# Recurrent mixer, output projection, layer norm and grouped top-2 expert layer

A Trainium2 kernel in raw Bass, and a series of changes to it. Each change is traced through the code, then its result is given.

The mixer walks four channel groups over five chunks of 416 tokens, splitting each fp32 operand into high and low parts on the scalar and vector engines for three-term matmuls, and stores its results to `y_scr`. During the middle groups `fill` zeroes blocks of `xs_scr`, `g_scr` and `o_scr` by DMA from `zero`, a view of `x_raw`, counted on `s_zo`. The projection then takes 17 token tiles through two PSUM accumulators `ps_m`, adds the residual, normalises, routes each token to two of sixteen experts and scatters rows into `xs_scr`. The expert phase runs planned 128-row steps that alternate `ps_h[0]` and `ps_h[1]`, and a last phase gathers two rows per token and normalises. Each engine runs its own stream, and counted semaphores order accesses between engines and DMA queues.

## The inputs

The reference program's inputs, by name, type and shape:

~~~text
x_prompt: float32 [1, 2048, 1024]
x_sample: float32 [1, 32, 1024]
state_conv_a: float32 [1, 1, 2, 512]
state_conv_b: float32 [1, 1, 3, 512]
state_lru_h: float32 [1, 1, 512]
ln1_g: float32 [1, 1024]
ln1_b: float32 [1, 1024]
w_in: float32 [1, 1024, 2560]
conv_a_w: float32 [1, 3, 512]
conv_b_w: float32 [1, 4, 512]
conv_b_bias: float32 [1, 512]
lru_wa: float32 [1, 8, 64, 64]
lru_ba: float32 [1, 512]
lru_wx: float32 [1, 8, 64, 64]
lru_bx: float32 [1, 512]
lru_lambda: float32 [1, 512]
w_out: float32 [1, 1024, 1024]
ln2_g: float32 [1, 1024]
ln2_b: float32 [1, 1024]
w_router_group: float32 [1, 1024, 4]
w_router_expert: float32 [1, 1024, 16]
moe_w1: float32 [1, 16, 1024, 256]
moe_w3: float32 [1, 16, 1024, 256]
moe_w2: float32 [1, 16, 256, 1024]
~~~

## The kernel

This version passes the check below. Parts that the changes do not touch are left out, as marked.

~~~python
from contextlib import ExitStack
import concourse.bass as bass
from concourse import mybir
F32 = mybir.dt.float32
F32R = mybir.dt.float32r
I32 = mybir.dt.int32
ALU = mybir.AluOpType
ACT = mybir.ActivationFunctionType
AX = mybir.AxisListType
P = 128
D = 1024
KT = D // P
SEQ, DEC = 2048, 32
TOK = SEQ + DEC
CHUNK = 416
NCH = TOK // CHUNK
HEAD = SEQ - (NCH - 1) * CHUNK
GAP = 3
EXT = HEAD + GAP + DEC
LRU_N = EXT + 1
GROUPS = 4
MT = 5
WP = MT + 1
XP = KT // 2
NT = -(-TOK // P)
TAIL = TOK - (NT - 1) * P
ROWS = NT * P
NG, NE_G, NE = 4, 4, 16
FE = 256
FT = FE // P
TOPK = 2
STEPS = (TOPK * TOK + NE * P) // P
NR = NG + NE
ALPHA = 2.0 ** 0.25
LN_EPS = 1e-5
GELU_A, GELU_B = 0.7978845608028654, 0.7978845608028654 * 0.044715
CAP = TOK
XS = 4
FEWEST = -(-TOPK * TOK // P)
NRING = 8
GROUPED = [(t, 2) for t in range(0, NT - 3, 2)] + [(NT - 3, 1), (NT - 2, 2)]
(CA0, CA1, CA2, CB0, CB1, CB2, CB3, CBIAS, RBIAS, IBIAS, LAM, HA0, HA1, HB0, HB1, HB2, HPREV, NCOL) = range(18)
SA_P, SB_P, SA_S, SB_S, SH_P, SH_S, NST = 0, 2, 5, 7, 10, 11, 12
C_ID, C_TRI, C_ONE, C_IO = 0, P, 2 * P, 3 * P
C_DEC = 4 * P
C_THR, C_TOK, C_VAL, C_INV = (C_DEC + NG + NT * i for i in range(4))
C_SEG = C_INV + NT
NSMALL = C_SEG - C_DEC
C_PAD = C_SEG + NT * NE
NCONST = C_PAD + 1
class Mixer:
    pass
def mixer(nc, ctx, x_t, w_in, w_lru, w_out, chan, y_scr, states, x_rows, wreg, x_raw, xs_scr, g_scr, o_scr):
    def sb(name, shape, dt=F32):
        return ctx.enter_context(nc.sbuf_tensor(name, shape, dt))
    def sem(name):
        return ctx.enter_context(nc.semaphore(name))
    shapes = ("x_hi", [P, KT, TOK]), ("x_lo", [P, KT, TOK])
    with ExitStack() as own:
        x_hi, x_lo = (own.enter_context(nc.sbuf_tensor(n, shape, F32R)) for n, shape in shapes)
# ... lines 61 to 66 left out
    vb = sb("vb", [P, 3 + EXT + 2])
    u = sb("u", [P, 2 + EXT + 1])
    xc = sb("xc", [P, LRU_N])
    xc_hi = sb("xc_hi", [P, LRU_N], F32R)
    xc_lo = sb("xc_lo", [P, LRU_N], F32R)
    ya = sb("ya", [P, EXT + 1])
    gel = sb("gel", [P, CHUNK])
    yb = sb("yb", [P, LRU_N])
    a_t = sb("a_t", [P, LRU_N])
    b_t = sb("b_t", [P, LRU_N])
    i_t = sb("i_t", [P, LRU_N])
    h_carry = sb("h_carry", [P, 1])
    stash = sb("stash", [P, GROUPS, NST])
    sp4 = sb("sp4", [P, GROUPS])
    nsp4 = sb("nsp4", [P, GROUPS])
    hrb = sb("hrb", [P, GROUPS])
    hib = sb("hib", [P, GROUPS])
    sp_t = sb("sp_t", [P, 8, GROUPS])
    zero = x_raw[:].rearrange("p a b c -> p (a b c)")[:, 0:D]
    ps_vb_c = ctx.enter_context(nc.psum_tensor("ps_vb_c", [P, 2, 512], F32))
    ps_va_b = ctx.enter_context(nc.psum_tensor("ps_va_b", [P, 2, 512], F32))
    ps_r_i = ctx.enter_context(nc.psum_tensor("ps_r_i", [P, 2, 512], F32))
    ps_g = ctx.enter_context(nc.psum_tensor("ps_g", [P, 512], F32))
    ps_vb, ps_c, ps_va, ps_b, ps_r, ps_i = (t[:, i] for t in (ps_vb_c, ps_va_b, ps_r_i) for i in range(2))
    ps = [ps_vb, ps_c, ps_va, ps_b, ps_g]
    wo_hi, wo_lo = x_hi[:, :, 0:D], x_lo[:, :, 0:D]
    tile_at = lambda t, base: [t[:, :, base + i * P:base + (i + 1) * P] for i in range(2)]
    y_hi, y_lo = tile_at(x_hi, D), tile_at(x_lo, D)
    y_raw = tile_at(x_hi_p, D + 2 * P)
    x1_t = tile_at(x_lo_p, D + 2 * P)
    squares, wr = x_lo_p[:, 0:3, D + 4 * P:D + 5 * P], x_hi_p[:, :, D + 4 * P:D + 4 * P + NR]
    row = lambda t, i: t[:, i].rearrange("p k n -> p (k n)")
    ring = [row(t, i) for t in (w_hi_p, w_lo_p) for i in range(NRING // 2)]
    ln_g, ln_b = row(w_hi_p, 4), row(w_lo_p, 4)
    assert D + 5 * P <= (NCH - 1) * CHUNK and XP * 2 == KT and MT == 5 and P * KT == D
    s_w0 = sem("s_w0")
    s_yraw = [sem(f"s_yraw{i}") for i in range(2)]
# ... lines 104 to 137 left out
    s_st_out = sem("s_st_out")
    s_zero, s_zo = sem("s_zero"), sem("s_zo")
    def segs(last):
        return [(0, 0, HEAD), (HEAD, HEAD + GAP, DEC)] if last else [(0, 0, CHUNK)]
    W_OUT = GROUPS * WP
    READ = (GROUPS - 1) * NCH + NCH - 2
# ... lines 144 to 163 left out
    def mix_sync(sp):
        def load_x(c, pieces):
            for n in pieces:
                if not (isinstance(c, int) and c == 0 and n < 2):
                    sp.wait_ge(s_xlo, c * XP + (n - 1))
                sp.dma_start(x_raw[:, n % 2], x_t[:, 2 * n:2 * n + 2, bass.ds(c * CHUNK, CHUNK)]).then_inc(s_xraw[n % 2], 16)
        def store_y(j, c, last):
            q = j * NCH + c
            for src, s_ready, s_out, half in ((ya, s_ya, s_ya_out, 0), (yb, s_yb, s_yb_out, GROUPS)):
                sp.wait_ge(s_ready, q + 1)
                row = y_scr[bass.ds(j + half, 1)].rearrange("o p t -> p (o t)")
                if last:
                    sp.dma_start(row[:, SEQ - HEAD:SEQ], src[:, 0:HEAD]).then_inc(s_out, 16)
                    sp.dma_start(row[:, SEQ:TOK], src[:, HEAD + GAP:EXT]).then_inc(s_out, 16)
                else:
                    sp.dma_start(row[:, bass.ds(c * CHUNK, CHUNK)], src[:, 0:CHUNK]).then_inc(s_out, 16)
        sp.dma_start(w_raw[:, 0], w_in[0]).then_inc(s_w0, 16)
        early, late = range(XP // 2), range(XP // 2, XP)
        for c in range(2):
            load_x(c, range(XP))
        load_x(2, early)
        with sp.Fori(0, NCH - 3) as c:
            store_y(0, c, False)
            load_x(c + 2, late)
            load_x(c + 3, early)
        store_y(0, NCH - 3, False)
        load_x(NCH - 1, late)
        store_y(0, NCH - 2, False)
        store_y(0, NCH - 1, True)
        with sp.Fori(1, GROUPS - 1) as j:
            with sp.Fori(0, NCH - 1) as c:
                store_y(j, c, False)
            store_y(j, NCH - 1, True)
        with sp.Fori(0, NCH - 1) as c:
            store_y(GROUPS - 1, c, False)
        stored = 16 * (GROUPS * (NCH + 1) - 2)
        sp.wait_ge(s_ya_out, stored)
        sp.wait_ge(s_yb_out, stored)
        sp.wait_ge(s_mm[MT - 1], READ + 1)
        for t in range(2):
            sp.dma_start(y_raw[t], y_scr[:, :, t * P:t * P + P].rearrange("k p t -> p k t")).then_inc(s_yraw[t], 16)
        for t in range(2):
            sp.wait_ge(s_mm[t], GROUPS * NCH)
            sp.dma_start(ring[t], x_rows[t * P:t * P + P, :]).then_inc(s_x[t], 16)
        store_y(GROUPS - 1, NCH - 1, True)
        sp.wait_ge(s_st, GROUPS)
        sp.dma_start(states, stash[:]).then_inc(s_st_out, 16)
        sp.wait_ge(s_ya_out, 16 * GROUPS * (NCH + 1))
# ... lines 212 to 246 left out
    def raw_piece(i):
        return (w_raw[:, i % 2], w_hi[:, i], w_lo[:, i]) if i < MT else (w_raw[:, i % 2, 0:2], l_hi[:], l_lo[:])
    def mix_scalar(act):
        def split_w(j, i):
            raw, hi, _ = raw_piece(i)
            if isinstance(j, int) and j == 0 and i == 0:
                act.wait_ge(s_w0, 16)
            else:
                act.wait_ge(s_wraw[i % 2], 16 * (j * (WP // 2) + (i // 2 + i % 2)))
            act.wait_ge(s_mm[i] if i < MT else s_ri, j * NCH)
            act.activation(hi, raw, ACT.Copy).then_inc(s_whi, 1)
        def split_w_out(k):
            if k < KT:
                act.wait_ge(s_wraw[k % 2], 16 * (W_OUT // 2 + (k // 2 + k % 2)))
                act.wait_ge(s_mm[MT - 1], READ)
                act.activation(wo_hi[:, k], w_raw[:, k % 2].rearrange("p k n -> p (k n)"), ACT.Copy).then_inc(s_whi, 1)
            elif k < KT + 2:
                act.wait_ge(s_yraw[k - KT], 16)
                act.activation(y_hi[k - KT], y_raw[k - KT], ACT.Copy).then_inc(s_yhi, 1)
        def split_x(c, n):
            act.wait_ge(s_xraw[n % 2], 16 * (c * (XP // 2) + (n // 2 + 1)))
            act.activation(x_hi[:, 2 * n:2 * n + 2, bass.ds(c * CHUNK, CHUNK)], x_raw[:, n % 2], ACT.Copy).then_inc(s_xhi, 1)
        def step(j, c, last, split):
            q = j * NCH + c
# ... lines 271 to 321 left out
        def first(i):
            if i < 3:
                split_w(0, 3 + i)
            if i in (2, 3):
                for n in range(XP // 2):
                    split_x(1, (i - 2) * (XP // 2) + n)
            if i == 3:
                act.wait_ge(s_sp, 1)
                act.activation(sp_t[:, 1], sp_t[:, 0], ACT.Exp, scale=-1.0).then_inc(s_spe, 1)
            if i == 4:
                act.wait_ge(s_sp, 15)
        step(0, 0, False, first)
        with act.Fori(1, NCH - 1) as c:
            step(0, c, False, lambda i: split_x(c + 1, i) if i < XP else None)
        step(0, NCH - 1, True, lambda i: split_w(1, i))
        def fill(q):
            act.wait_ge(s_zero, 1)
            for i in range(2):
                for rows in (xs_scr[bass.ds((q * 2 + i) * CAP, P), :], o_scr[bass.ds((q * 2 + i) * P + (STEPS - NE) * P, P), :]):
                    act.dma_start(rows, zero).then_inc(s_zo, 16)
                act.dma_start(g_scr[bass.ds((q * 2 + i) * CAP, P), :], zero[:, 0:1]).then_inc(s_zo, 16)
        with act.Fori(1, GROUPS - 1) as j:
            with act.Fori(0, NCH - 1) as c:
                fill((j - 1) * (NCH - 1) + c)
                step(j, c, False, None)
            step(j, NCH - 1, True, lambda i: split_w(j + 1, i))
        assert (GROUPS - 2) * (NCH - 1) * 2 == NE and STEPS - NE < FEWEST
        def last_splits(i):
            for k in ((4, 5), (6,), (7,), (8, 9), (), ())[i]:
                split_w_out(k)
        with act.Fori(0, NCH - 2) as c:
            step(GROUPS - 1, c, False, None)
        step(GROUPS - 1, NCH - 2, False, lambda i: split_w_out(i) if i < XP else None)
        step(GROUPS - 1, NCH - 1, True, last_splits)
    def mix_vector(dve):
        def split_w(j, i):
            raw, hi, lo = raw_piece(i)
            dve.wait_ge(s_whi, j * WP + (i + 1))
            dve.tensor_tensor(lo, raw, hi.bitcast(F32), ALU.subtract).then_inc(s_wlo, 1)
        def split_w_out(k):
            if k < KT:
                dve.wait_ge(s_whi, W_OUT + (k + 1))
                dve.tensor_tensor(wo_lo[:, k], w_raw[:, k % 2].rearrange("p k n -> p (k n)"),
                                  wo_hi[:, k].bitcast(F32), ALU.subtract).then_inc(s_wlo, 1)
            elif k < KT + 2:
                dve.wait_ge(s_yhi, k - KT + 1)
                dve.tensor_tensor(y_lo[k - KT], y_raw[k - KT], y_hi[k - KT].bitcast(F32), ALU.subtract).then_inc(s_ylo, 1)
        def split_x(c, n):
            dve.wait_ge(s_xhi, c * XP + (n + 1))
            at = bass.ds(c * CHUNK, CHUNK)
            dve.tensor_tensor(x_lo[:, 2 * n:2 * n + 2, at], x_raw[:, n % 2],
                              x_hi[:, 2 * n:2 * n + 2, at].bitcast(F32), ALU.subtract).then_inc(s_xlo, 1)
        def step(j, c, last, split):
# ... lines 375 to 512 left out
        def first(i):
            if i < 3:
                split_w(0, 3 + i)
            if i in (2, 3):
                for n in range(XP // 2):
                    split_x(1, (i - 2) * (XP // 2) + n)
            if i == 3:
                softplus()
# ... lines 521 to 523 left out
        step(0, NCH - 1, True, lambda i: split_w(1, i))
        dve.memset(zero, 0.0).then_inc(s_zero, 1)
        with dve.Fori(1, GROUPS - 1) as j:
            with dve.Fori(0, NCH - 1) as c:
                step(j, c, False, None)
            step(j, NCH - 1, True, lambda i: split_w(j + 1, i))
        def last_splits(i):
            for k in ((4, 5), (6,), (7,), (8, 9), (), ())[i]:
                split_w_out(k)
# ... lines 533 to 545 left out
class Router:
    def __init__(self, nc, ctx, logits, hot, place, small, xs_scr, g_scr, ring):
        def sb(name, shape, dt=F32):
            return ctx.enter_context(nc.sbuf_tensor(name, shape, dt))
        def sem(name):
            return ctx.enter_context(nc.semaphore(name))
# ... lines 552 to 572 left out
    def then(self, dve, ins):
        self.count += 1
        ins.then_inc(self.s_dve, 1)
        dve.wait_ge(self.s_dve, self.count)
    def assign(self, dve, n):
# ... lines 578 to 584 left out
        def first_max(out, diff):
            then(dve.scalar_tensor_tensor(out=q4, in0=diff, scalar=0.0, in1=dec, op0=ALU.is_ge, op1=ALU.mult))
            then(dve.tensor_reduce(mx, q4, AX.X, ALU.max))
            then(dve.tensor_tensor(out, q4, bc(mx), ALU.is_equal))
# ... lines 589 to 610 left out
        for c, oh in enumerate((oh0, oh1)):
            then(dve.tensor_tensor(self.hot[:, c, g].rearrange("p t (g e) -> p t g e", g=NG), goh_b,
                                   oh.unsqueeze(2).broadcast_to((P, m, NG, NE_G)), ALU.mult))
        dve.tensor_tensor(self.both[:, 0:m], self.hot[:, 0, g], self.hot[:, 1, g], ALU.add).then_inc(self.s_asg, 1)
    def gate_exp(self, act, n):
        m = GROUPED[n][1]
        act.wait_ge(self.s_m2, n + 1)
        if n:
            act.wait_ge(self.s_wts, n)
        act.activation(self.gex[:, 0:m], self.dif[:, 0:m], ACT.Exp).then_inc(self.s_exp, 1)
    def counts(self, pe, n, bank, before, ones):
        m = GROUPED[n][1]
        pe.wait_ge(self.s_asg, n + 1)
        if n:
            pe.wait_ge(self.s_read, n)
        rhs = self.both[:, 0:m].rearrange("p t e -> p (t e)")
        pe.matmul(bank[:, 0:m * NE], before, rhs, start=True, stop=True)
        pe.matmul(bank[:, 2 * NE:(2 + m) * NE], ones, rhs, start=True, stop=True).then_inc(self.s_cnt, 1)
    def places(self, dve, n, bank):
        t0, m = GROUPED[n]
# ... lines 631 to 651 left out
    def scatter(self, pool, n):
        t0, m = GROUPED[n]
        pool.wait_ge(self.s_sl, n + 1)
        todo = [(t, TAIL if t == NT - 1 else P, c) for t in range(t0, t0 + m) for c in range(TOPK)]
        for t, rows, c in todo:
            pool.indirect_dma_start(self.xs_scr, bass.IndirectOffsetOnAxis(self.sli[0:rows, t, c:c + 1], 0),
                                    self.ring[t % NRING][0:rows], None).then_inc(self.s_sc[n % 4], 16)
        pool.wait_ge(self.s_wts, n + 1)
        for t, rows, c in todo:
            pool.indirect_dma_start(self.g_scr, bass.IndirectOffsetOnAxis(self.sli[0:rows, t, c:c + 1], 0),
                                    self.wts[0:rows, t, c:c + 1], None).then_inc(self.s_gs, 16)
    def landed(self, n):
        return 16 * TOPK * sum(GROUPED[i][1] for i in range(n % 4, n + 1, 4))
def mix_project_phase(nc, x_t, w_in, w_lru, chan, y_scr, states, x_rows, w_out, w_router, ln, consts_in,
                      xs_scr, g_scr, o_scr, logits, small, wreg, x_raw, rt):
    with ExitStack() as ctx:
        mx = mixer(nc, ctx, x_t, w_in, w_lru, w_out, chan, y_scr, states, x_rows, wreg, x_raw, xs_scr, g_scr, o_scr)
        mix_sync, mix_gpsimd, mix_tensor, mix_scalar, mix_vector = mx.engines
        STEPS_MIX = GROUPS * NCH
        LAST = len(GROUPED) - 1
        def sb(name, shape, dt=F32):
            return ctx.enter_context(nc.sbuf_tensor(name, shape, dt))
        def sem(name):
            return ctx.enter_context(nc.semaphore(name))
        squares, wr, ring = mx.squares, mx.wr, mx.ring
        ident, before, ones = (squares[:, i] for i in range(3))
        wo_hi, wo_lo, y_hi, y_lo, y_raw, x1_t = mx.wo_hi, mx.wo_lo, mx.y_hi, mx.y_lo, mx.y_raw, mx.x1_t
        ln_g, ln_b = mx.ln_g, mx.ln_b
        stats = sb("stats", [P, 2, 2, 6])
# ... lines 681 to 683 left out
        eps = sb("eps", [P, 1])
        ps_m = [mx.banks[i][:].rearrange("p b n -> p (b n)") for i in range(2)]
        ps_t = mx.banks[2][:].rearrange("p b (k n) -> p (b k) n", n=P)
        ps_c = mx.banks[3]
        ps_l = ctx.enter_context(nc.psum_tensor("ps_l", [P, 512], F32))
# ... lines 689 to 693 left out
        s_m = sem("s_pm")
        s_s = sem("s_s")
        s_bn, s_mv = sem("s_bn"), sem("s_mv")
        s_std, s_rstd = sem("s_std"), sem("s_rstd")
# ... lines 698 to 701 left out
        def ends_at(t):
            return [n for n, (t0, m) in enumerate(GROUPED) if t0 + m - 1 == t]
        @block.gpsimd
        def _(pool):
            mix_gpsimd(pool)
            pool.wait_ge(mx.s_mm[MT - 1], STEPS_MIX - 1)
            pool.dma_start(squares, consts_in[:, C_ID:C_ID + 3 * P].rearrange("p (a n) -> p a n", n=P)).then_inc(s_c, 16)
            pool.dma_start(wr, w_router).then_inc(s_c, 16)
            pool.dma_start(small[:], consts_in[:, C_DEC:C_SEG]).then_inc(s_sm, 16)
# ... lines 711 to 713 left out
            pool.dma_start(ln_b, ln[:, 1]).then_inc(s_ln, 16)
            pool.wait_ge(mx.s_zo, 3 * NE * 16)
            for n in range(LAST - 1):
                rt.scatter(pool, n)
# ... lines 718 to 736 left out
        def _(pe):
            def project(t, ks):
                par = t % 2
                for k in ks:
                    if k == 0:
                        pe.wait_ge(s_ylo, t + 1)
                        if t >= 2:
                            pe.wait_ge(s_s, t - 1)
                        else:
                            for read in ((mx.s_vb, mx.s_c), (mx.s_u, mx.s_ya))[par]:
                                pe.wait_ge(read, STEPS_MIX)
                    if t == 0:
                        pe.wait_ge(mx.s_wlo, GROUPS * WP + k + 1)
                    for n, (y, w) in enumerate(((y_hi, wo_hi), (y_hi, wo_lo), (y_lo, wo_hi))):
                        for f in range(2):
                            mm = pe.matmul(ps_m[par][:, f * 512:f * 512 + 512], y[par][:, k], w[:, k, f * 512:f * 512 + 512],
                                           start=(k == 0 and n == 0), stop=(k == KT - 1 and n == 2))
                if ks[-1] == KT - 1:
                    mm.then_inc(s_m, 1)
            def turn(t):
                pe.wait_ge(s_x1, t + 1)
                if t == 0:
                    pe.wait_ge(mx.s_thi, STEPS_MIX)
                    pe.wait_ge(s_c, 32)
                else:
                    pe.wait_ge(s_x1t, t)
                for k in range(KT):
                    mm = pe.transpose(ps_t[:, k], ring[t % NRING][:, k * P:(k + 1) * P], ident)
                mm.then_inc(s_tr, 1)
            def route(t):
                pe.wait_ge(s_x1t, t + 1)
                pe.wait_ge(s_lo, t + 1)
                for k in range(KT):
                    mm = pe.matmul(ps_l[:, 0:NR], x1_t[t % 2][:, k], wr[:, k], start=(k == 0), stop=(k == KT - 1))
                mm.then_inc(s_l, 1)
            mix_tensor(pe)
            early, late = list(range(KT - 2)), list(range(KT - 2, KT))
            for t in range(NT):
                project(t, early)
                if t >= 1:
                    turn(t - 1)
                for n in ends_at(t - 2):
                    if n == 0:
                        pe.wait_ge(mx.s_gel, STEPS_MIX)
                    rt.counts(pe, n, ps_c, before, ones)
                project(t, late)
                if t >= 1:
                    route(t - 1)
            turn(NT - 1)
            route(NT - 1)
        @block.scalar
        def _(act):
            mix_scalar(act)
            for t in range(NT):
                par = t % 2
                if t + 2 < NT:
                    act.wait_ge(s_yraw[par], (t // 2 + 1) * 16 + 16)
                    act.wait_ge(s_m, t + 1)
                    act.activation(y_hi[par], y_raw[par], ACT.Copy).then_inc(s_yhi, 1)
                act.wait_ge(s_mv, t + 1)
                act.activation(std[:, par:par + 1], mv[:, par, 1:2], ACT.Sqrt, bias=eps[:]).then_inc(s_std, 1)
                act.wait_ge(s_tr, t + 1)
                if t >= 2:
                    act.wait_ge(s_l, t - 1)
                act.activation(x1_t[par], ps_t, ACT.Copy).then_inc(s_x1t, 1)
                for n in ends_at(t - 1):
                    rt.gate_exp(act, n)
        @block.vector
        def _(dve):
            def logits_out(t):
                dve.wait_ge(s_l, t + 1)
                dve.tensor_copy(logits[:, t], ps_l[:, 0:NR]).then_inc(s_lo, 1)
            dve.memset(eps[:], LN_EPS).then_inc(s_lo, 1)
            mix_vector(dve)
            dve.wait_ge(s_sm, 32)
            rt.then(dve, dve.tensor_scalar(rt.start[:], rt.start[:], float(CAP), None, ALU.mult))
            rt.then(dve, dve.tensor_copy(rt.run[:], rt.start[:]))
            dve.wait_ge(s_ln, 32)
            dve.wait_ge(mx.s_zo, 3 * NE * 16)
            for t in range(NT):
                par, v = t % 2, ring[t % NRING]
                dve.wait_ge(s_m, t + 1)
                dve.wait_ge(s_x[t % 4], 16 * (t // 4) + 16)
                for f in range(2):
                    c = slice(f * 512, f * 512 + 512)
                    ins = dve.scalar_tensor_tensor(out=v[:, c], in0=v[:, c], scalar=ALPHA, in1=ps_m[par][:, c],
                                                   op0=ALU.mult, op1=ALU.add)
                ins.then_inc(s_s, 1)
                dve.wait_ge(s_s, t + 1)
                for f in range(2):
                    ins = dve.bn_stats(stats[:, par, f], v[:, f * 512:f * 512 + 512])
                ins.then_inc(s_bn, 1)
                dve.wait_ge(s_bn, t + 1)
                dve.bn_aggr(mv[:, par], stats[:, par]).then_inc(s_mv, 1)
                if t == NT - 3:
                    dve.wait_ge(s_ylo, NT - 2)
                    dve.memset(y_raw[0], 0.0).then_inc(s_pad, 1)
                if t + 2 < NT:
                    dve.wait_ge(s_yhi, t + 3)
                    dve.tensor_tensor(y_lo[par], y_raw[par], y_hi[par].bitcast(F32), ALU.subtract).then_inc(s_ylo, 1)
                dve.wait_ge(s_mv, t + 1)
                dve.scalar_tensor_tensor(out=v, in0=v, scalar=mv[:, par, 0:1], in1=ln_g,
# ... lines 839 to 853 left out
class ExpertWeights:
    def __init__(self, nc, ctx):
        def sb(name, shape, dt=F32):
            return ctx.enter_context(nc.sbuf_tensor(name, shape, dt))
        def sem(name):
            return ctx.enter_context(nc.semaphore(name))
# ... lines 860 to 868 left out
    def half(self, tensor, at, i):
        return tensor[:, at, i * (KT // 2):(i + 1) * (KT // 2)].rearrange("p o k n -> p (o k) n")
    def raw_half(self, i):
        return self.w13_raw[:, i * (KT // 2):(i + 1) * (KT // 2)]
    def hi13(self, act, n, at):
        for i in range(2):
            act.wait_ge(self.s_r13[i], n * 16 + 16)
            act.activation(self.half(self.w13_hi, at, i), self.raw_half(i), ACT.Copy).then_inc(self.s_13hi, 1)
    def lo13(self, eng, n, at, halves=(0, 1)):
        for i in halves:
            eng.wait_ge(self.s_13hi, n * 2 + (i + 1))
            eng.tensor_tensor(self.half(self.w13_lo, at, i), self.raw_half(i),
                              self.half(self.w13_hi, at, i).bitcast(F32), ALU.subtract).then_inc(self.s_13lo, 1)
    def hi2(self, act, n, at):
        act.wait_ge(self.s_r2, n * 16 + 16)
        act.activation(self.w2_hi[:, at].rearrange("p o k n -> p (o k) n"), self.w2_raw[:], ACT.Copy).then_inc(self.s_2hi, 1)
    def lo2(self, eng, n, at):
        eng.wait_ge(self.s_2hi, n + 1)
        eng.tensor_tensor(self.w2_lo[:, at].rearrange("p o k n -> p (o k) n"), self.w2_raw[:],
                          self.w2_hi[:, at].rearrange("p o k n -> p (o k) n").bitcast(F32),
                          ALU.subtract).then_inc(self.s_2lo, 1)
def moe_phase(nc, rt, xs_scr, g_scr, o_scr, w13, w2, ln, consts_in, wreg, sfin):
    with ExitStack() as ctx:
        def sb(name, shape, dt=F32):
            return ctx.enter_context(nc.sbuf_tensor(name, shape, dt))
        def sem(name):
            return ctx.enter_context(nc.semaphore(name))
        ew = ExpertWeights(nc, ctx)
        w13_hi, w13_lo, w2_hi, w2_lo = ew.w13_hi, ew.w13_lo, ew.w2_hi, ew.w2_lo
        s_13lo, s_2lo = ew.s_13lo, ew.s_2lo
        rows = lambda t, a, b: t[:, a:b].rearrange("p a k n -> p a (k n)")
        xr, xg, out = rows(wreg[2], 0, XS), rows(wreg[3], 0, 2), rows(wreg[3], 2, 4)
        gate = sb("gate", [P, XS])
        consts = sb("consts_sb", [P, NCONST])
        plan = sb("plan", [1, 3, STEPS + 2], I32)
        xt_hi = sb("xt_hi", [P, 2, KT, P], F32R)
        xt_lo = sb("xt_lo", [P, 2, KT, P], F32R)
# ... lines 906 to 919 left out
        ps_x = ctx.enter_context(nc.psum_tensor("ps_x", [P, KT, P], F32))
        ps_h = [ctx.enter_context(nc.psum_tensor(f"ps_h{i}", [P, 2 * FE], F32)) for i in range(2)]
        ps_ht = ctx.enter_context(nc.psum_tensor("ps_ht", [P, 4, P], F32))
        ps_o = [ctx.enter_context(nc.psum_tensor(f"ps_o{i}", [P, 512], F32)) for i in range(2)]
        ps_c = ctx.enter_context(nc.psum_tensor("ps_cnt2", [P, 512], F32))
# ... lines 925 to 934 left out
        LAST = len(GROUPED) - 1
        def steps(eng, emit):
            eng.wait_ge(s_plan, 1)
            pairs = eng.value_load(plan[0:1, 0, STEPS + 1:STEPS + 2], min_val=0, max_val=(STEPS - NE) // 2) + NE // 2
            emit(0, 0, 0, 2)
            emit(1, 1, 0, 2)
            with eng.Fori(1, STEPS // 2 - 1) as h:
                with eng.If(h < pairs - 1):
                    emit(h * 2, 0, h, 2)
                    emit(h * 2 + 1, 1, h, 2)
            emit(pairs * 2 - 2, 0, pairs - 1, 1)
            emit(pairs * 2 - 1, 1, pairs - 1, 0)
            return pairs * 2 - 1, pairs - 1
        def count(eng, value):
            return value if isinstance(value, int) else eng.compute_val(value)
        def early(s, n):
            return isinstance(s, int) and s < n
        def slot(par, h):
            return bass.ds((h % 2) * 2 + par, 1)
        def flat(ap):
            return ap.rearrange("p o n -> p (o n)")
        @block.sync
        def _(sp):
            def load(s, par):
                row = sp.value_load(plan[0:1, 1, bass.ds(s, 1)], min_val=0, max_val=NE * CAP - P)
                read = count(sp, s - 1)
                if not early(s, 2):
                    sp.wait_ge(s_xr, read)
                    sp.wait_ge(s_tx, read)
                sp.dma_start(xg[:, par], xs_scr[bass.ds(row, P), :]).then_inc(s_xg[par], 16)
                return row
            def load_gate(s, par, h, row):
                there, free = count(sp, h * 16), count(sp, s - (XS - 1))
                if not early(s, 2):
                    sp.wait_ge(s_g[par], there)
                if not early(s, XS):
                    sp.wait_ge(s_ev, free)
                sp.dma_start(gate[:, slot(par, h)], g_scr[bass.ds(row, P), :]).then_inc(s_g[par], 16)
            def store(s, par):
                sp.wait_ge(s_ev, s + 1)
                sp.dma_start(o_scr[bass.ds(s * P, P), :], out[:, par]).then_inc(s_st[par], 16)
            def step(s, par, h, left):
                if left == 2:
                    row = load(s + 3, 1 - par)
                if not early(s, 1):
                    store(s - 1, 1 - par)
                if left == 2:
                    load_gate(s + 3, 1 - par, h + 1 + par, row)
            sp.dma_start(consts[:], consts_in).then_inc(s_con, 16)
            sp.wait_ge(s_plan, 1)
            for n in range(LAST - 3, LAST + 1):
# ... lines 986 to 1001 left out
            def load(e, half=None):
                raw, src, done = (ew.w2_raw[:], w2, ew.s_r2) if half is None else (ew.raw_half(half), w13, ew.s_r13[half])
                at = slice(0, None) if half is None else slice(half * (KT // 2), (half + 1) * (KT // 2))
                src = src[e][:, at] if isinstance(e, int) else src[bass.ds(e, 1), :, at].rearrange("o p k n -> p (o k) n")
                pool.dma_start(raw, src).then_inc(done, 16)
# ... lines 1007 to 1030 left out
        def _(pe):
            def turn(s, par, h):
                pe.wait_ge(s_xg[par], h * 16 + 16)
                pe.wait_ge(s_xlo, s)
                for k in range(KT):
                    mm = pe.transpose(ps_x[:, k], xg[:, par, k * P:(k + 1) * P], consts[:, C_ID:C_ID + P])
                mm.then_inc(s_tx, 1)
            def output(s, expert):
                at = expert % 2
                pe.wait_ge(s_hlo, s + 1)
                pe.wait_ge(s_2lo, expert + 1)
                pe.wait_ge(s_ev, s)
                for k in range(FT):
                    for n, (x, w) in enumerate(((ht_hi, w2_hi), (ht_hi, w2_lo), (ht_lo, w2_hi))):
                        for f in range(2):
                            mm = pe.matmul(ps_o[f][:], x[:, k],
                                           w[:, bass.ds(at, 1), k, f * 512:f * 512 + 512].rearrange("p o n -> p (o n)"),
                                           start=(k == 0 and n == 0), stop=(k == FT - 1 and n == 2))
                mm.then_inc(s_o, 1)
            def step(s, par, h, left):
# ... lines 1051 to 1058 left out
                for k in range(KT):
                    for n, (x, w) in enumerate(((xt_hi, w13_hi), (xt_hi, w13_lo), (xt_lo, w13_hi))):
                        mm = pe.matmul(ps_h[par][:], x[:, par, k], w[:, bass.ds(at, 1), k].rearrange("p o n -> p (o n)"),
                                       start=(k == 0 and n == 0), stop=(k == KT - 1 and n == 2))
                mm.then_inc(s_h, 1)
                if not early(s, 1):
                    output(s - 1, pe.value_load(plan[0:1, 0, bass.ds(s - 1, 1)], min_val=0, max_val=NE - 1))
                pe.wait_ge(s_hid, s + 1)
                for k in range(FT):
                    mm = pe.transpose(ps_ht[:, k], hid[:, k * P:(k + 1) * P], consts[:, C_ID:C_ID + P])
                mm.then_inc(s_th, 1)
            pe.wait_ge(s_con, 16)
            rt.counts(pe, LAST, ps_c, consts[:, C_TRI:C_TRI + P], consts[:, C_ONE:C_ONE + P])
            pe.wait_ge(s_vals, 1)
            pe.wait_ge(rt.s_read, LAST + 1)
            for i in range(3):
                mm = pe.matmul(ps_c[0:1, 128 + i * (STEPS + 1):128 + (i + 1) * (STEPS + 1)], vals[:, i:i + 1],
                               consts[:, C_ID:C_ID + STEPS + 1], start=True, stop=True)
            mm.then_inc(s_pp, 1)
            turn(0, 0, 0)
            last, _ = steps(pe, step)
            output(last, pe.value_load(plan[0:1, 0, bass.ds(last, 1)], min_val=0, max_val=NE - 1))
        @block.scalar
        def _(act):
            def h_hi(s):
                act.wait_ge(s_th, s + 1)
                act.activation(ht_hi[:], ps_ht[:, 0:FT], ACT.Copy).then_inc(s_hhi, 1)
            def x_hi(s, par):
                act.wait_ge(s_tx, s + 1)
                if not early(s, 2):
                    act.wait_ge(s_h, s - 1)
                act.activation(xt_hi[:, par], ps_x[:], ACT.Copy).then_inc(s_xhi, 1)
            def residual(s, par, h):
                act.wait_ge(s_xg[par], h * 16 + 16)
                if not early(s, XS):
                    act.wait_ge(s_ev, s - (XS - 1))
                act.activation(flat(xr[:, slot(par, h)]), xg[:, par], ACT.Copy, scale=ALPHA / 2).then_inc(s_xr, 1)
            def step(s, par, h, left):
# ... lines 1097 to 1107 left out
                act.wait_ge(s_hid, s)
                act.activation(sil[:], ps_h[par][:, 0:FE], ACT.Silu).then_inc(s_sil, 1)
                with act.If(split):
                    if not early(s, 1):
# ... lines 1112 to 1123 left out
        def _(dve):
            def then(ins):
                rt.then(dve, ins)
            def h_lo(s):
                dve.wait_ge(s_hhi, s + 1)
                dve.tensor_tensor(ht_lo[:], ps_ht[:, 0:FT], ht_hi[:].bitcast(F32), ALU.subtract).then_inc(s_hlo, 1)
            def x_lo(s, par):
                dve.wait_ge(s_xhi, s + 1)
                dve.tensor_tensor(xt_lo[:, par], ps_x[:], xt_hi[:, par].bitcast(F32), ALU.subtract).then_inc(s_xlo, 1)
            def evict(s, par, h):
                dve.wait_ge(s_o, s + 1)
                dve.wait_ge(s_xr, s + 1)
                if not early(s, 2):
                    dve.wait_ge(s_st[par], h * 16)
                for f in range(2):
                    c = slice(f * 512, f * 512 + 512)
                    ins = dve.tensor_tensor(out[:, par, c], ps_o[f][:], flat(xr[:, slot(par, h), c]), ALU.add)
                ins.then_inc(s_ev, 1)
            def step(s, par, h, left):
# ... lines 1143 to 1154 left out
                dve.scalar_tensor_tensor(out=hid[:], in0=sil[:], scalar=gate[:, slot(par, h)],
                                         in1=ps_h[par][:, FE:2 * FE], op0=ALU.mult, op1=ALU.mult).then_inc(s_hid, 1)
                with dve.If(split):
                    ew.lo13(dve, expert + 1, at, (1,))
# ... lines 1159 to 1164 left out
            def plan_steps():
# ... lines 1166 to 1172 left out
                dve.tensor_tensor(step_of[:, 0:NE - 1], back[:, 1:NE], back[:, 0:NE - 1], ALU.subtract)
                then(dve.tensor_tensor_scan(ecum, consts[:, C_ONE:C_ONE + NE], ntile, 0.0, ALU.mult, ALU.add))
                dve.tensor_scalar(pairs[:, 0:1], ecum[0:1, NE - 1:NE], float(1 - NE), None, ALU.add)
                then(dve.tensor_scalar(past[:], ecum[:, 0:NE - 1], tok1, None, ALU.is_lt))
# ... lines 1177 to 1186 left out
                then(dve.scalar_tensor_tensor(out=scol[:, 5:6], in0=scol[:, 1:2], scalar=back[:, 0:1], in1=scol[:, 3:4],
                                              op0=ALU.add, op1=ALU.min))
                dve.scalar_tensor_tensor(out=vals[:, 1:2], in0=vals[:, 0:1], scalar=float(CAP), in1=scol[:, 5:6],
                                         op0=ALU.mult, op1=ALU.add).then_inc(s_vals, 1)
                dve.wait_ge(s_pp, 1)
                dve.tensor_copy(plan[:, :, 0:STEPS + 1],
                                ps_c[0:1, 128:128 + 3 * (STEPS + 1)].rearrange("p (a s) -> p a s", a=3))
                dve.tensor_scalar(plan[:, 0, STEPS + 1:STEPS + 2], pairs[:, 0:1], 1, None, ALU.logical_shift_right).then_inc(s_plan, 1)
            def slots():
                then(dve.tensor_tensor(base, ecum, ntile, ALU.subtract))
# ... lines 1197 to 1200 left out
                then(dve.tensor_tensor(fix, up, back, ALU.subtract))
                bt = lambda ap: ap.unsqueeze(1).broadcast_to((P, NT, NE))
                then(dve.tensor_tensor(big[:], rt.place[:], bt(thr), ALU.is_ge))
                then(dve.tensor_tensor(big[:], big[:], bt(fix), ALU.mult))
# ... lines 1205 to 1221 left out
def finish_phase(nc, o_scr, y_out, wreg, ln, sfin):
    with ExitStack() as ctx:
        def sb(name, shape, dt=F32):
            return ctx.enter_context(nc.sbuf_tensor(name, shape, dt))
        def sem(name):
            return ctx.enter_context(nc.semaphore(name))
# ... lines 1228 to 1241 left out
        def _(pool):
            for t in range(NT):
                n = P if t < NT - 1 else TAIL
                for c, to in enumerate((v, v1)):
                    pool.indirect_dma_start(to[0:n, t], None, o_scr,
                                            bass.IndirectOffsetOnAxis(sfin[0:n, c, t:t + 1], 0)).then_inc(s_in[t], 16)
        @block.sync
        def _(sp):
            sp.dma_start(ln2[:], ln[:, 2:4]).then_inc(s_ln, 16)
            for t in range(NT):
                n = P if t < NT - 1 else TAIL
                sp.wait_ge(s_y, t + 1)
                sp.dma_start(y_out[t * P:t * P + n, :], v[0:n, t]).then_inc(s_out, 16)
            sp.wait_ge(s_out, 16 * NT)
        @block.scalar
        def _(act):
            for t in range(NT):
                n = P if t < NT - 1 else TAIL
                act.wait_ge(s_mv, t + 1)
                act.activation(std[0:n, t:t + 1], mv[0:n, t, 1:2], ACT.Sqrt, bias=eps[0:n]).then_inc(s_std, 1)
        @block.vector
        def _(dve):
            def norm(t):
                n = P if t < NT - 1 else TAIL
                dve.wait_ge(s_std, t + 1)
                dve.reciprocal(rstd[0:n, t:t + 1], std[0:n, t:t + 1]).then_inc(s_rstd, 1)
                dve.scalar_tensor_tensor(out=v[0:n, t], in0=v[0:n, t], scalar=mv[0:n, t, 0:1], in1=ln2[0:n, 0],
                                         op0=ALU.subtract, op1=ALU.mult).then_inc(s_xg, 1)
                dve.wait_ge(s_rstd, t + 1)
                dve.wait_ge(s_xg, t + 1)
                dve.scalar_tensor_tensor(out=v[0:n, t], in0=v[0:n, t], scalar=rstd[0:n, t:t + 1], in1=ln2[0:n, 1],
                                         op0=ALU.mult, op1=ALU.add).then_inc(s_y, 1)
# ... lines 1274 to 1288 left out
def program(nc, x_t, x_rows, w_in, w_lru, chan, w_out, w_router, ln, w13, w2, consts_in, y_out, states):
    y_scr = nc.dram_tensor("y_scr", (KT, P, ROWS), F32, kind="Internal").ap()
    xs_scr = nc.dram_tensor("xs_scr", (NE * CAP, D), F32, kind="Internal").ap()
    g_scr = nc.dram_tensor("g_scr", (NE * CAP, 1), F32, kind="Internal").ap()
    o_scr = nc.dram_tensor("o_scr", (STEPS * P, D), F32, kind="Internal").ap()
    with ExitStack() as ctx:
        x_raw = ctx.enter_context(nc.sbuf_tensor("x_raw", [P, 2, 2, CHUNK], F32))
# ... lines 1296 to 1300 left out
        small = ctx.enter_context(nc.sbuf_tensor("small", [P, NSMALL], F32))
        sfin = ctx.enter_context(nc.sbuf_tensor("sfin", [P, TOPK, NT], I32))
        shape = [P, MT, KT, P]
        with ExitStack() as own:
            w_hi, w_lo = (own.enter_context(nc.sbuf_tensor(n, shape, F32R)) for n in ("w_hi", "w_lo"))
        w_hi_p, w_lo_p = (ctx.enter_context(nc.sbuf_tensor(n, shape, F32)) for n in ("w_hi_p", "w_lo_p"))
# ... lines 1307 to 1357 left out
def states_of(s):
    rows = s.transpose(2, 1, 0).reshape(NST, GROUPS * P)
    return [rows[SA_P:SA_P + 2].reshape(1, 1, 2, -1), rows[SB_P:SB_P + 3].reshape(1, 1, 3, -1), rows[SH_P].reshape(1, 1, -1),
            rows[SA_S:SA_S + 2].reshape(1, 1, 2, -1), rows[SB_S:SB_S + 3].reshape(1, 1, 3, -1), rows[SH_S].reshape(1, 1, -1)]
_INS = ("x_t", "x_rows", "w_in", "w_lru", "chan", "w_out", "w_router", "ln", "w13", "w2", "consts")
_OUTS = (("y_out", (TOK, D)), ("states", (P, GROUPS, NST)))
def kernel(**inputs):
# ... lines 1365 to 1370 left out
    args = [nc.dram_tensor(f"in_{n}", arrays[f"in_{n}"].shape, F32, kind="ExternalInput").ap() for n in _INS]
    args += [nc.dram_tensor(f"out_{n}", shape, F32, kind="ExternalOutput").ap() for n, shape in _OUTS]
# ... lines 1373 to 1377 left out
~~~

## The check

Each version is built for the chip and then run in the instruction-level simulator with its race detector on. The run must end, and the outputs must be finite and agree with the reference within bounds. A version can fail by a data race (a PSUM bank conflict among them), a semaphore race, a deadlock, NaN or inf, wrong values, a read of memory that it has not written, or a refusal by the build. The simulator fills memory that was never written with NaN and refuses most reads of bytes that still belong to an earlier tile.

## Change 1, to the kernel above

~~~diff
--- before.py
+++ after.py
@@ -782,6 +782,9 @@
                 project(t, late)
                 if t >= 1:
                     route(t - 1)
+            pe.wait_ge(s_s, NT - 1)
+            for i in range(20):
+                pe.matmul(ps_m[NT % 2][:, 0:512], y_hi[(NT - 1) % 2][:, 0], wo_hi[:, 0, 0:512], start=True, stop=True)
             turn(NT - 1)
             route(NT - 1)
         @block.scalar
@@ -1075,6 +1078,8 @@
                 mm = pe.matmul(ps_c[0:1, 128 + i * (STEPS + 1):128 + (i + 1) * (STEPS + 1)], vals[:, i:i + 1],
                                consts[:, C_ID:C_ID + STEPS + 1], start=True, stop=True)
             mm.then_inc(s_pp, 1)
+            for i in range(40):
+                pe.matmul(ps_h[1][:, 0:P], consts[:, C_ID:C_ID + P], consts[:, C_ID:C_ID + P], start=True, stop=True)
             turn(0, 0, 0)
             last, _ = steps(pe, step)
             output(last, pe.value_load(plan[0:1, 0, bass.ds(last, 1)], min_val=0, max_val=NE - 1))
~~~

The change adds twenty matmuls into `ps_m[NT % 2]` after the projection loop, behind a wait on `s_s`, and forty matmuls into `ps_h[1]` before `turn(0, 0, 0)`. Two things are to be checked: whether `s_s` at `NT - 1` means the vector engine has finished reading `ps_m[NT % 2]`, and whether nothing reads `ps_h[1]` before a later `start=True` matmul overwrites it.

`NT` is 17, so the target is `ps_m[1]`. In `project` the odd tiles write `ps_m[1]`, the last being tile 15; tile 16 writes `ps_m[0]`. The vector loop puts one `ins.then_inc(s_s, 1)` per tile on the second of its two reads of `ps_m[par]`, so `s_s` at 16 counts tiles 0 to 15. The last reader of `ps_m[1]` is done. The operands `y_hi[0]` and `wo_hi[:, 0]` are those tile 16's projection has just used, and the scalar rewrite of `y_hi[par]` stops at `t + 2 < NT`. `turn(NT - 1)` waits for tile 16's `s_x1` anyway, so the new wait closes no circle.

`ps_h[1]` is 512 fp32 columns, one whole bank, and `pe.wait_ge(s_con, 16)` covers `consts`. Its readers, the `Silu` and the product into `hid`, take the result of steps with `par` 1, first `emit(1, 1, 0, 2)`. The Trainium skill ("TensorE: Matmul & The Clock Gate") states that matmuls start and complete in program order. The forty therefore finish before step 1's `start=True` matmul overwrites all 512 columns. No added matmul carries an increment, so every count stands.

Verdict: it passes the check.

Result: the version passed the check.

## Change 2, to the kernel above

~~~diff
--- before.py
+++ after.py
@@ -35,6 +35,7 @@
 LN_EPS = 1e-5
 GELU_A, GELU_B = 0.7978845608028654, 0.7978845608028654 * 0.044715
 CAP = TOK
+ZC = 256
 XS = 4
 FEWEST = -(-TOPK * TOK // P)
 NRING = 8
@@ -82,7 +83,7 @@
     hrb = sb("hrb", [P, GROUPS])
     hib = sb("hib", [P, GROUPS])
     sp_t = sb("sp_t", [P, 8, GROUPS])
-    zero = x_raw[:].rearrange("p a b c -> p (a b c)")[:, 0:D]
+    zero = x_raw[:, 0, 0, 0:ZC]
     ps_vb_c = ctx.enter_context(nc.psum_tensor("ps_vb_c", [P, 2, 512], F32))
     ps_va_b = ctx.enter_context(nc.psum_tensor("ps_va_b", [P, 2, 512], F32))
     ps_r_i = ctx.enter_context(nc.psum_tensor("ps_r_i", [P, 2, 512], F32))
@@ -338,7 +339,8 @@
             act.wait_ge(s_zero, 1)
             for i in range(2):
                 for rows in (xs_scr[bass.ds((q * 2 + i) * CAP, P), :], o_scr[bass.ds((q * 2 + i) * P + (STEPS - NE) * P, P), :]):
-                    act.dma_start(rows, zero).then_inc(s_zo, 16)
+                    act.dma_start(rows.rearrange("p (a d) -> p a d", d=ZC),
+                                  zero.unsqueeze(1).broadcast_to((P, D // ZC, ZC))).then_inc(s_zo, 16)
                 act.dma_start(g_scr[bass.ds((q * 2 + i) * CAP, P), :], zero[:, 0:1]).then_inc(s_zo, 16)
         with act.Fori(1, GROUPS - 1) as j:
             with act.Fori(0, NCH - 1) as c:
~~~

The change narrows `zero` to `ZC` columns of `x_raw` and has `fill` write the rows of `xs_scr` and `o_scr` from a broadcast of it. Two things are to be checked: whether the broadcast source and the rearranged rows match in shape and cover all `D` columns, and whether the `memset` behind `s_zero` writes every element of `zero` that the DMAs read.

`D // ZC` is 4, so `zero.unsqueeze(1).broadcast_to((P, D // ZC, ZC))` has shape 128 by 4 by 256. Each `rows` is 128 rows of 1024 columns, and `rearrange("p (a d) -> p a d", d=ZC)` gives the same shape, four runs of 256 that name columns 0 to 1023 once each. Only the source repeats, which the Trainium skill ("DMA: Bandwidth & Descriptors") allows. A `fill` call still issues six DMAs; `q` runs 0 to 7, so 48 DMAs of 16 bring `s_zo` to 768, exactly `3 * NE * 16`. Both waits on that value keep their meaning.

`dve.memset(zero, 0.0).then_inc(s_zero, 1)` uses the same name, so it writes all 256 columns on 128 partitions, and `act.wait_ge(s_zero, 1)` stands before the first DMA. The DMAs read those 256 columns or `zero[:, 0:1]`, nothing beyond. The view fits, since 256 is below `CHUNK`, 416. The old view was the first 1024 of `x_raw`'s 1664 elements per partition and the new one is the first 256 of these, so every order that protected the old range protects the new one.

Verdict: it passes the check.

Result: the version passed the check.

## Change 3, on top of change 2

~~~diff
--- before.py
+++ after.py
@@ -191,6 +191,14 @@
         load_x(NCH - 1, late)
         store_y(0, NCH - 2, False)
         store_y(0, NCH - 1, True)
+        sp.wait_ge(s_zero, 1)
+        for e in range(NE):
+            sp.dma_start(xs_scr[e * CAP:e * CAP + P, :].rearrange("p (a d) -> p a d", d=ZC),
+                         zero.unsqueeze(1).broadcast_to((P, D // ZC, ZC))).then_inc(s_zo, 16)
+            sp.dma_start(g_scr[e * CAP:e * CAP + P, :], zero[:, 0:1]).then_inc(s_zo, 16)
+        for n in range(FEWEST, STEPS):
+            sp.dma_start(o_scr[n * P:n * P + P, :].rearrange("p (a d) -> p a d", d=ZC),
+                         zero.unsqueeze(1).broadcast_to((P, D // ZC, ZC))).then_inc(s_zo, 16)
         with sp.Fori(1, GROUPS - 1) as j:
             with sp.Fori(0, NCH - 1) as c:
                 store_y(j, c, False)
~~~

The change has the sync engine also issue zero-fill DMAs to `xs_scr`, `g_scr` and `o_scr`, counted on `s_zo`, while `fill` stays. Two things are to be checked: whether `s_zo` at `3 * NE * 16` means that every zero write has landed before `rt.scatter` writes, and whether writes to the same rows from the sync and scalar queues are ordered.

`fill` runs for `q` 0 to 7 with six DMAs each: 48 DMAs, 768 on `s_zo`, which is `3 * NE * 16`. The sync engine adds 32 DMAs for `xs_scr` and `g_scr` and 15 for `o_scr` (`FEWEST` 33 to `STEPS` 48), another 752. The total becomes 1520, so 768 no longer shows that any particular zero write has landed, and `rt.scatter` can start with zeros still in flight. That is one fault, but the scatter comes only after the mixer; the next one is met earlier.

`fill` writes `xs_scr` rows from `(q * 2 + i) * CAP`, so blocks 0 to 15; the sync loop writes blocks `e * CAP` for `e` 0 to 15, the same rows. Both streams guard these writes with a wait for `s_zero` at 1, and no printed line of either waits on `s_zo`. With block 0 issued on the scalar queue and again on the sync queue, the Trainium skill ("DMA: Bandwidth & Descriptors") gives no order except a waited completion semaphore. Two unordered writes to `xs_scr` are a data race. Both carry zeros, so that overlap alone would not harm a chip; a zero landing after the scatter would.

Verdict: it fails with a data race.

Result: the version failed with a data race.

~~~text
RaceCondition: Single-core race (core 0)
WRITE(xs_scr) without proper synchronization with prior op WRITE(xs_scr) that updates s_zo to 16, but this WRITE only waited on s_zo >= 0. Both are SDMA packets (numbered per (queue, engine) ring, over the whole run, in the order their producers registered them): prior is packets on HWDGE queue of Activation (qActDynamicHW) engines 0,1,2,3,4,5,6,7,8,9,10,11,12,13,14,15 (#0 on engine 0); current is packets on HWDGE queue of SP (qSPDynamicHW) engines 0,1,2,3,4,5,6,7,8,9,10,11,12,13,14,15 (#33 on engine 0): different DMA queues, and nothing but a waited semaphore orders packets across queues. Rem [cut]
[cut]
~~~
